# A change to a kernel

A Trainium2 kernel in Tile. Each change is traced through the code before it is run; then its result is given, and at the end why.

## The inputs

From the reference program:

~~~python
D_MODEL = 1024
BATCH = 1
SEQ = 512
DEPTH = 2
DEC_BATCH = 8
DEC_SEQ = 1
PAST_LEN = 2048
PAGE_SIZE = 128
N_A_LAYERS = DEPTH // 2
N_B_LAYERS = DEPTH - N_A_LAYERS
POOL_WINDOWS = (2, 4, 8, 16)
N_POOL_GROUPS = len(POOL_WINDOWS)
POOL_GROUP = D_MODEL // N_POOL_GROUPS
POOL_BUF = max(POOL_WINDOWS) - 1
HEAD_DIM = 64
N_HEADS = D_MODEL // HEAD_DIM
N_KV_HEADS = 4
GROUP = N_HEADS // N_KV_HEADS
KV_DIM = N_KV_HEADS * HEAD_DIM
WINDOW = 128
BLOCK = WINDOW
ROT_DIM = HEAD_DIM // 4
ROPE_THETA = 500000.0
D_FF = 2816
EPS = 1e-5
kernel_name = 'yoco_pool_swa_sink_macaron_step'
_drawn_inputs = setup_inputs
def setup_inputs(seed: int = 0) -> dict:
    key = jax.random.key(seed)
    ks = jax.random.split(key, 20)
    f32 = jnp.float32
    wb = min(WINDOW, PAST_LEN)
    nrm = lambda k, s, sc: jax.random.normal(k, s, f32) * sc
    return {
        'x_prompt': nrm(ks[0], (BATCH, SEQ, D_MODEL), 1.0),
        'x_sample': nrm(ks[1], (DEC_BATCH, DEC_SEQ, D_MODEL), 1.0),
        'state_pool': nrm(ks[2], (N_A_LAYERS, DEC_BATCH, POOL_BUF, D_MODEL), 1.0),
        'cache_k_win': nrm(ks[3], (DEC_BATCH, wb, N_KV_HEADS, HEAD_DIM), 1.0),
        'cache_v_win': nrm(ks[4], (DEC_BATCH, wb, N_KV_HEADS, HEAD_DIM), 1.0),
        'norm_g': 1.0 + nrm(ks[5], (DEPTH, 3, D_MODEL), 0.05),
        'ffn_w_gate': nrm(ks[6], (DEPTH, 2, D_MODEL, D_FF), D_MODEL ** -0.5),
        'ffn_w_up': nrm(ks[7], (DEPTH, 2, D_MODEL, D_FF), D_MODEL ** -0.5),
        'ffn_w_down': nrm(ks[8], (DEPTH, 2, D_FF, D_MODEL), D_FF ** -0.5),
        'pool_w': nrm(ks[9], (N_A_LAYERS, N_POOL_GROUPS, POOL_GROUP, POOL_GROUP), POOL_GROUP ** -0.5),
        'pool_scale': 1.0 + nrm(ks[10], (N_A_LAYERS, D_MODEL), 0.1),
        'kv_norm_g': 1.0 + nrm(ks[11], (D_MODEL,), 0.05),
        'w_kv': nrm(ks[12], (D_MODEL, 2 * KV_DIM), D_MODEL ** -0.5),
        'w_q': nrm(ks[13], (N_B_LAYERS, D_MODEL, N_HEADS * HEAD_DIM), D_MODEL ** -0.5),
        'w_o': nrm(ks[14], (N_B_LAYERS, N_HEADS * HEAD_DIM, D_MODEL), (N_HEADS * HEAD_DIM) ** -0.5),
        'attn_sinks': nrm(ks[15], (N_B_LAYERS, N_HEADS), 0.5),
        'final_norm_g': 1.0 + nrm(ks[16], (D_MODEL,), 0.05),
    }
def setup_inputs(seed=0):
    import zlib
    import numpy as np
    out = dict(_drawn_inputs(seed))
    spreads = {}
    factors = {'attn_sinks': 8.0}
    for name, (base, spread) in spreads.items():
        noise = np.random.default_rng([zlib.crc32(name.encode()), seed]).standard_normal(out[name].shape)
        drawn = base * np.exp(spread * noise) if base else spread * noise
        out[name] = __import__('jax').numpy.asarray(drawn.astype(out[name].dtype))
    for name, factor in factors.items():
        out[name] = (out[name] * factor).astype(out[name].dtype)
    return out
~~~

## The kernel

This version passes the check below. Parts that the changes do not touch are left out, as marked.

~~~python
import math
from contextlib import ExitStack
import numpy as np
import concourse.bass as bass
import concourse.tile as tile
from concourse import mybir
from concourse.masks import make_identity
from concourse._compat import with_exitstack
F32 = mybir.dt.float32
F32R = mybir.dt.float32r
I32 = mybir.dt.int32
AF = mybir.ActivationFunctionType
ALU = mybir.AluOpType
AX = mybir.AxisListType
P = 128
D = 1024
KT = 8
FF = 2816
SP = 512
NS = 8
TOK = SP + NS
TW = TOK + NS
H = TOK // 2
PARTS = (8, 8, 6)
NH = 3
FIRST = 264
NPL = (4, 3, 2, 3)
SEVEN = {(0, 1), (1, 1), (2, 1), (3, 1)}
HD = 64
NB = SP // P
WINS = (2, 4, 8, 16)
EPS = 1e-5
PAST = 2048
NEG = -1.0e30
C_MASK = 0
C_COS = C_MASK + 512
C_SIN = C_COS + TOK
C_SEL = C_SIN + TOK
C_AB = C_SEL + 32
C_CG = C_AB + 2
C_SG = C_CG + TOK
C_END = C_SG + TOK
B_G = 0
B_S = 512
B_T = 520
B_W = 776
PLAN = """
q6 q7 z0 e3 S0 l0 q8 l1 X0 C0 z1 q9 r1 S1 e4 S2 q10 T0 X1 q11 q12 X2 t0 C1 L0 e5 S3 V0 z2 z3 T1
X3 q13 v0 q14 C2 T2 S4 e6 S5 X4 t1 C3 X5 C4 q15 V1 t2 v1 T3 S6 T4 e7 X6 11 r2 t3 C5 C6 S7 V2 t4
V3 v2 v3 10 T5 X7 z4 t5 T6 C7 t6 V4 S8 V5 X8 w0 v4 T7 C8 S9 V6 z5 X9 w1 z6 S10 X10 w2 h0 t7 T8
v5 z7 V7 h1 v6 12 S11 C9 13 t8 v7 X11 C10 w3 T9 V8 h2 20 S12 X12 T10 l2 t9 w4 C11 h3 v8 t10 V9
S13 v9 30 X13 h4 w5 T11 40 V10 v10 S14 C12 41 T12 C13 t11 s1 V11 s3 s2 s0 X14 t12 o0 o1 T13 v11
w6 S15 X15 t13 w7 l3 s4 o2 V12 C14 v12 w8 h5 V13 T14 o3 w9 t14 C15 o4 w10 v13 V14 h6 T15 o5 s6
w11 o6 t15 s5 v14 V15 v15 w12 h7 o7 s7
"""
GATHERS = ((0, 1), (2, 3), (4, 5, 6, 7))
ON_ACT = (2, 1, 1, 0, 1, 2, 2, 1, 0, 2, 0, 2, 0, 0, 1, 0)
ON_POOL = (0, 0, 0, 1, 0, 0, 1, 0, 0, 1, 2, 2, 2, 2, 0, 2)
FILL_T = (0, 0, 0, 0, 0, 0, 2, 1, 0, 0, 1, 0, 0, 0, 0, 0)
FILL_V = (0, 0, 1, 0, 2, 0, 1, 0, 2, 0, 0, 0, 0, 0, 0, 0)
# ... lines 61 to 101 left out
def rows(raw):
    return raw.rearrange("p k c -> p (k c)").rearrange("p (r k c) -> p r k c", r=2, k=KT)
class Weights:
    def __init__(self, nc, rawp, splp, chunks_ahead, ahead):
        self.nc, self.rawp, self.splp = nc, rawp, splp
        self.ca, self.ahead = chunks_ahead, ahead
        self.chunks, self.items = [], []
        self.nl = self.na = self.ns = self.ng = 0
        self.late = None
        self.slow = set()
        self.stop = 10**9
        self.pin = lambda ins: ins
    def chunk(self, *dmas):
        self.chunks.append([list(dmas), None, None])
        return len(self.chunks) - 1
    def piece(self, ch, view):
        self.items.append([ch, view, None])
    def home(self, ch, view, dst):
        self.items.append([ch, view, dst])
    def last(self):
        if self.late is not None:
            self.piece(*self.late)
            self.late = None
    def load(self, i):
        while self.nl <= min(i, len(self.chunks) - 1):
            self.begin(len(self.chunks[self.nl][0]))
            self.nl += 1
    def begin(self, n):
        c = self.chunks[self.nl]
        if c[1] is None:
            c[1] = self.rawp.tile([P, KT, 256], F32, tag="raw", name=f"raw{self.nl}")
        for f in c[0][:n]:
            f(c[1])
        c[0] = c[0][n:]
    def add_up(self, i):
        while self.na <= min(i, len(self.chunks) - 1):
            c = self.chunks[self.na]
            if c[2]:
                c[2](c[1])
            self.na += 1
    def combos(self, ch, again):
        G, V, tmp = self.nc.gpsimd, self.nc.vector, {}
        def blk(raw, r, c):
            return rows(raw)[:, r - 1, 4 * c - 4 : 4 * c, :]
        def loaded(raw):
            s1 = self.splp.tile([P, 4, P], F32, tag="S", name="S", bufs=4)
            tmp[1] = s1
            again(s1)
            G.dma_start(s1, blk(raw, 2, 2), accum_op=ALU.add)
            G.dma_start(blk(raw, 2, 1), blk(raw, 1, 1), accum_op=ALU.add)
        self.chunks[ch][2] = loaded
        def s2(raw):
            V.tensor_tensor(blk(raw, 1, 1), blk(raw, 1, 1), tmp[1], op=ALU.add)
            return blk(raw, 1, 1)
        def s4(raw):
            V.tensor_tensor(blk(raw, 1, 2), blk(raw, 1, 2), blk(raw, 1, 1), op=ALU.add)
            return blk(raw, 1, 2)
# ... lines 159 to 167 left out
    def sums(self, ch, again):
        v = self.combos(ch, again)
        for name in ("A11", "S1"):
            self.piece(ch, v[name])
        self.last()
        for name in ("S2", "A12", "S4", "S3"):
            self.piece(ch, v[name])
        self.late = (ch, v["A22"])
# ... lines 176 to 190 left out
    def _split(self, i):
        nc = self.nc
        while self.ns <= min(i, len(self.items) - 1):
# ... lines 194 to 197 left out
            n = src.shape[1]
            if it[2] is not None:
                dh, dl = it[2]()
                wh = wl = None
            else:
                wh = self.splp.tile([P, 4, P], F32R, tag="wh", name="wh")
                wl = self.splp.tile([P, 4, P], F32R, tag="wl", name="wl")
                dh, dl = wh[:, :n, :], wl[:, :n, :]
            if len(src.shape) == 4:
                dh = dh.rearrange("p k (e d) -> p k e d", e=2)
                dl = dl.rearrange("p k (e d) -> p k e d", e=2)
            pin = self.pin if wh is not None else self.pin_home
            pin(nc.scalar.activation(dh, src, AF.Copy))
            pin(nc.vector.tensor_tensor(dl, src, dh.bitcast(F32), op=ALU.subtract))
            it[2] = (wh, wl)
            held = any(c < it[0] for c, _, _ in self.items[self.ns + 1 : self.ns + 3])
# ... lines 214 to 218 left out
    def get(self):
        self._split(self.ng)
        w = self.items[self.ng][2]
        self.ng += 1
        return w
    def prefetch(self):
        self._split(min(self.ng - 1 + self.ahead, self.stop))
@with_exitstack
def yoco_step(ctx, tc, ins, outs):
# ... lines 228 to 231 left out
    V, S, T = nc.vector, nc.scalar, nc.tensor
    cp = ctx.enter_context(tc.tile_pool(name="cp", bufs=1))
    big = ctx.enter_context(tc.tile_pool(name="big", bufs=8))
    rawp = ctx.enter_context(tc.tile_pool(name="rawp", bufs=3))
    splp = ctx.enter_context(tc.tile_pool(name="splp", bufs=6))
    psp = ctx.enter_context(tc.tile_pool(name="psp", bufs=4, space=bass.MemoryType.PSUM))
    cnt = [0]
    def duo():
        cnt[0] += 1
        return psp.tile([P, 2, 512], F32, tag="ps", name=f"ps{cnt[0]}")
    def ps():
        return duo()[:, 0, :]
    def pair(tags, shape, dtype=F32R):
        return tuple(big.tile(shape, dtype, tag=t, name=t) for t in tags)
    XX, TT, HH = ("xh", "xl"), ("th", "tl"), ("hh", "hl")
    ordered = [False]
    def seq(ins):
        return later(ins) if ordered[0] else ins
    def split(dst, src, scale=None):
        hi, lo = dst
        if scale is None:
            S.activation(hi, src, AF.Copy)
            V.tensor_tensor(lo, src, hi.bitcast(F32), op=ALU.subtract)
        else:
            S.activation(hi, src, AF.Copy, scale=scale)
            V.scalar_tensor_tensor(lo, src, scale, hi.bitcast(F32), op0=ALU.mult, op1=ALU.subtract)
    def later(ins):
        return tc.keep_in_program_order(ins)
    W = Weights(nc, rawp, splp, 2, 5)
    W.pin_home = later
    def ld(dst, src):
        return lambda raw: later(nc.sync.dma_start(dst(raw), src))
    def plain(ch, kt, col):
        n = (kt + 1) // 2
        for k0, k1 in ((0, n), (n, kt)):
            W.piece(ch, lambda raw, k0=k0, k1=k1: raw[:, k0:k1, col : col + P])
            W.last()
    wk = {}
    def last_piece(k, c):
        cols = slice(P, 256) if c == 2 else slice(0, 256)
        o = 0 if c == 2 else P
        def dst():
            if c == 2:
                wk[k] = pair(XX, [P, NH * P])
            return [z[:, o : o + cols.stop - cols.start] for z in wk[k]]
        return (lambda raw: raw[:, k, cols]), dst
    def plan_ffn(l, f):
# ... lines 279 to 281 left out
        t0 = 0
        for pi, n in enumerate(PARTS):
            for j in range(t0, t0 + n):
                c = slice(j * P, (j + 1) * P)
# ... lines 286 to 292 left out
                )
                if j < NPL[2 * l + f]:
                    for k0 in (0, 4):
                        for o in (0, 1):
                            W.piece(ch, lambda raw, k0=k0, o=o: rows(raw)[:, o, k0 : k0 + 4, :])
                else:
                    W.sums(ch, ld(lambda t: t, u3[:, :4, c]))
            if (2 * l + f, pi) in SEVEN:
                tiles = []
                for m in range(0, KT, 2):
# ... lines 303 to 315 left out
            for c in range(4):
                ch = W.chunk(ld(lambda raw, n=n: raw[:, :n, :], d3[:, t0 : t0 + n, c * 256 : (c + 1) * 256]))
                if (l, f) == (1, 1) and t0 + n == sum(PARTS) and c > 1:
                    if c == 2:
                        plain(ch, n, 0)
                    for k in range(n):
                        W.home(ch, *last_piece(k, c))
                    continue
                plain(ch, n, 0)
                plain(ch, n, P)
            t0 += n
    plan_ffn(0, 0)
# ... lines 328 to 369 left out
    ident = cp.tile([P, P], F32, name="ident")
    make_identity(nc, ident)
    ones = cp.tile([P, P], F32, name="ones")
    V.memset(ones, 1.0)
    eps = cp.tile([P, 1], F32, name="eps")
    nc.gpsimd.memset(eps, EPS)
    acc = cp.tile([P, TW], F32, name="acc")
    V.memset(acc[:, TOK:], 0.0)
    x = [cp.tile([P, TOK], F32, name=f"x{k}") for k in range(KT)]
    gT = cp.tile([P, 72], F32, name="gT")
    def gcol(n, k):
        return gT[:, n * 8 + k : n * 8 + k + 1]
    N_KV, N_FIN, N_PS = 6, 7, 8
    r_tok = cp.tile([P, 8], F32, name="r_tok")
    R = cp.tile([P, TOK], F32, name="R")
    def hcols(t, hf):
        return t[:, hf * H : (hf + 1) * H]
    def halves(t):
        return t.rearrange("p (h c) -> p h c", h=2)
    def square(k, pool, tag, order=lambda ins: ins):
        sq = pool.tile([P, TOK], F32, tag=tag, name="sq", bufs=1 if tag == "rp0" else 2)
        order(S.activation(sq, x[k], AF.Square))
        if k == 0:
            order(V.tensor_copy(acc[:, :TOK], sq))
        else:
            order(V.tensor_tensor(acc[:, :TOK], acc[:, :TOK], sq, op=ALU.add))
    pss_ = [None]
    nu = [2]
    def rstd_tok(tiles=(0, P, 2 * P, 3 * P, 400)):
        pss_[0] = duo()
# ... lines 400 to 403 left out
        v, y, t_ = (cp.tile([P, 7], F32, tag=n, name=n)[:, :nt] for n in ("nv", "ny", "nt"))
        later(V.tensor_scalar(v, pss[:, :nt], 1.0 / D, EPS, op0=ALU.mult, op1=ALU.add))
        seq(V.tensor_scalar(y.bitcast(I32), v.bitcast(I32), 1, None, op0=ALU.arith_shift_right))
# ... lines 407 to 412 left out
    def rstd_samples():
        pr2 = pss_[0][:, 0, 8 : 8 + NS]
        seq(T.matmul(pr2, r_tok[:, 4:5].broadcast_to([P, P]), ident[:, 112:120], start=True, stop=True))
        seq(S.copy(R[:, SP:], pr2))
    def rstd_all():
        pr, pr2 = pss_[0][:, 1, :], pss_[0][:, 0, 8 : 8 + NS]
        for t in range(4):
            T.matmul(
                pr[:, t * P : (t + 1) * P], r_tok[:, t : t + 1].broadcast_to([P, P]), ident, start=True, stop=True
            )
        T.matmul(pr2, r_tok[:, 4:5].broadcast_to([P, P]), ident[:, 112:120], start=True, stop=True)
        S.copy(R[:, :SP], pr)
        S.copy(R[:, SP:], pr2)
    def terms(w, xx):
        return ((w[0], xx[0]), (w[0], xx[1]), (w[1], xx[0]))
    def fill(bank, n, pin=seq):
        for _ in range(n):
            pin(T.matmul(bank[:, :P], ones, ones, start=True, stop=True))
    def mm(w, kk, mov, banks, first, last, halves=(0, 1), pin=seq, between=None):
        for i, (a, b) in enumerate(terms(w, mov)):
            for hf in halves:
                ins = T.matmul(
                    banks[:, hf, :H],
                    a[:, kk, :],
                    hcols(b, hf),
                    start=(first and i == 0),
                    stop=(last and i == 2),
                )
                pin(ins)
            if between is not None and i < 2:
                between()
    def mm_tile(mov, banks, prefetch=True):
        nk = len(mov)
        n = (nk + 1) // 2
        for k0, k1 in ((0, n), (n, nk)):
            w = W.get()
            if prefetch:
                W.prefetch()
            for k in range(k0, k1):
                mm(w, k - k0, mov[k], banks, k == 0, k == nk - 1)
    def product(mov, bank, more=False):
        w = W.get()
        W.prefetch()
        for kk in range(4):
            for i, (a, b) in enumerate(terms(w, mov[kk])):
                T.matmul(
                    bank[:, :H],
                    a[:, kk, :],
                    b,
                    start=(not more and kk == 0 and i == 0),
                    stop=(kk == 3 and i == 2),
                    skip_group_check=more,
                )
    def hidden(g, hs):
        hs.take(g)
    class Hidden(list):
        def __init__(self, tags):
            self.tags = tags
        def take(self, g):
            hp = pair(self.tags, [P, TOK])
            split(hp, g)
            self.append(hp)
    class HiddenSums:
        def __init__(self, tmp, mov, tags, n):
            self.tmp, self.mov, self.tags, self.n = tmp, mov, tags, n
            self.b = {q: [] for q in ("B11", "T1", "T2", "B21", "B22", "T3", "T4")}
            self.even = None
        def both(self, z, *names):
            for hf, q in enumerate(names):
                self.b[q].append(tuple(hcols(a, hf) for a in z))
        def more(self, k):
            if k == 0:
                return tuple(splp.tile([P, TOK], F32R, tag="S", name=q, bufs=4) for q in ("ph", "pl"))
            return tuple(self.tmp.tile([P, TOK], F32R, tag=q, name=q, bufs=3) for q in ("ph", "pl"))
        def take(self, g):
            k = len(self.b["T3"])
            if self.even is None:
                b11 = tuple(hcols(z, 1) for z in self.mov[k])
                split(b11, hcols(g, 0))
                self.b["B11"].append(b11)
                t12 = self.tmp.tile([P, TOK], F32, tag="u", name="t12", bufs=nu[0])
                t1 = hcols(t12, 0)
                V.tensor_tensor(t1, hcols(g, 0), hcols(g, 1), op=ALU.subtract)
                z = pair(self.tags, [P, TOK])
                self.both(z, "T1", "T2")
                if 2 * k + 2 == self.n:
                    split(tuple(hcols(a, 0) for a in z), t1)
                self.even = g, t12, z
                return
            (e, t12, z), self.even = self.even, None
            t1, t2 = hcols(t12, 0), hcols(t12, 1)
            t34 = self.tmp.tile([P, TOK], F32, tag="u", name="t34", bufs=nu[0])
            t3, t4 = hcols(t34, 0), hcols(t34, 1)
            V.scalar_tensor_tensor(t2, t1, -1.0, hcols(g, 1), op0=ALU.mult, op1=ALU.subtract)
            if 2 * k + 2 == self.n:
                split(tuple(hcols(a, 1) for a in z), t2)
            else:
                split(z, t12)
            w = pair(self.tags, [P, TOK])
            self.both(w, "B21", "B22")
            split(w, g)
            V.tensor_tensor(t3, hcols(g, 1), hcols(e, 1), op=ALU.subtract)
            V.scalar_tensor_tensor(t4, t2, -1.0, hcols(g, 0), op0=ALU.mult, op1=ALU.subtract)
            v = self.more(k)
            self.both(v, "T3", "T4")
            split(v, t34)
    copied, there = [], [False]
    def known():
        there[0] = True
        while copied:
            copied.pop(0)()
    def plain_tile(tmp, mov, hs, hooks):
        pg, pu = duo(), duo()
        for k0 in (0, 4):
            for banks in (pg, pu):
                w = W.get()
                W.prefetch()
                for k in range(k0, k0 + 4):
                    mm(w, k - k0, mov[k], banks, k == 0, k == KT - 1)
                if hooks:
                    hooks.pop(0)()
        plain_end(tmp, pg, pu, hs)
    def plain_end(tmp, pg, pu, hs):
        g = tmp.tile([P, TOK], F32, tag="g", name="g")
        t = tmp.tile([P, TOK], F32, tag="t", name="t")
        if not there[0]:
            S.copy(halves(g), pg[:, :, :H])
            S.copy(halves(t), pu[:, :, :H])
            def rest():
                V.tensor_tensor(g, g, R, op=ALU.mult)
                S.activation(g, g, AF.Silu)
                V.scalar_tensor_tensor(g, t, -1.0, g, op0=ALU.mult, op1=ALU.mult)
                hidden(g, hs)
            copied.append(rest)
        else:
            V.tensor_tensor(halves(g), pg[:, :, :H], halves(R), op=ALU.mult)
            S.activation(t, g, AF.Silu)
            V.scalar_tensor_tensor(halves(g), pu[:, :, :H], -1.0, halves(t), op0=ALU.mult, op1=ALU.mult)
            hidden(g, hs)
    unfinished = []
    def finish():
        if unfinished:
            unfinished.pop()()
    def strassen_tile(tmp, xx, tt, hs):
        B = lambda src, ks, hf: [tuple(hcols(z, hf) for z in src[k]) for k in ks]
        lo, up = range(4), range(4, 8)
        g = tmp.tile([P, TOK], F32, tag="g", name="g")
        t = tmp.tile([P, TOK], F32, tag="t", name="t")
        sa = tmp.tile([P, TOK], F32, tag="sa", name="sa")
        sb = tmp.tile([P, H], F32, tag="sb", name="sb", bufs=2)
        a, c = duo()[:, 0, :], duo()
        product(B(xx, lo, 0), a)
        S.copy(hcols(sa, 0), a[:, :H])
        product(B(tt, lo, 0), c[:, 1, :])
        S.copy(sb, c[:, 1, :H])
        finish()
        product(B(tt, lo, 1), a, True)
        S.copy(hcols(sa, 1), a[:, :H])
        product(B(xx, up, 0), c[:, 0, :])
        product(B(xx, up, 1), c[:, 1, :], True)
        V.tensor_tensor(halves(g), halves(sa), c[:, :, :H], op=ALU.add)
        V.tensor_tensor(g, g, R, op=ALU.mult)
# ... lines 575 to 577 left out
        def rest():
            V.tensor_tensor(hcols(g, 1), sb, hcols(t, 1), op=ALU.mult)
            product(B(tt, up, 1), a, True)
            V.tensor_tensor(hcols(g, 0), a[:, :H], hcols(t, 0), op=ALU.mult)
            hidden(g, hs)
        unfinished.append(rest)
    def strassen_down(tmp, hs):
        b, st = hs.b, {}
        def head(i):
            a, c = duo()[:, 0, :], duo()
            sa = tmp.tile([P, TOK], F32, tag="sa", name="sa")
            sb = tmp.tile([P, H], F32, tag="sb", name="sb", bufs=2)
            product(b["B11"], a)
            S.copy(hcols(sa, 0), a[:, :H])
            product(b["T1"], c[:, 1, :])
            S.copy(sb, c[:, 1, :H])
            st[i] = a, c, sa, sb
        def second(i):
            a, c, sa, sb = st[i]
            product(b["T2"], a, True)
            S.copy(hcols(sa, 1), a[:, :H])
        def third(i):
            a, c, sa, sb = st[i]
            product(b["B21"], c[:, 0, :])
            product(b["B22"], c[:, 1, :], True)
            u = tmp.tile([P, TOK], F32, tag="u", name="u", bufs=nu[0])
            V.tensor_tensor(halves(u), halves(sa), c[:, :, :H], op=ALU.add)
            V.tensor_tensor(u, u, R, op=ALU.mult)
            V.scalar_tensor_tensor(x[2 * i], u, -0.5, x[2 * i], op0=ALU.mult, op1=ALU.add)
            product(b["T3"], a, True)
            V.tensor_tensor(sb, sb, a[:, :H], op=ALU.add)
        def rest(i):
            a, c, sa, sb = st.pop(i)
            u = tmp.tile([P, TOK], F32, tag="u", name="u", bufs=nu[0])
            V.tensor_tensor(hcols(u, 1), sb, hcols(R, 1), op=ALU.mult)
            product(b["T4"], a, True)
            V.tensor_tensor(hcols(u, 0), a[:, :H], hcols(R, 0), op=ALU.mult)
            V.scalar_tensor_tensor(x[2 * i + 1], u, 0.5, x[2 * i + 1], op0=ALU.mult, op1=ALU.add)
        head(0)
# ... lines 617 to 629 left out
    def sums(tmp, n, tt):
        for k in range(4):
            xa = tmp.tile([P, TOK], F32, tag="sa", name="xa")
            xb = tmp.tile([P, TOK], F32, tag="sa", name="xb")
            for kk, xn in ((k, xa), (k + 4, xb)):
                S.activation(xn, x[kk], AF.Copy, scale=gcol(n, kk))
            t12 = tmp.tile([P, TOK], F32, tag="u", name="t12", bufs=nu[0])
            t34 = tmp.tile([P, TOK], F32, tag="u", name="t34", bufs=nu[0])
            b11, b12, b21, b22 = hcols(xa, 0), hcols(xa, 1), hcols(xb, 0), hcols(xb, 1)
            t1, t2, t3, t4 = hcols(t12, 0), hcols(t12, 1), hcols(t34, 0), hcols(t34, 1)
            later(V.tensor_tensor(t1, b11, b12, op=ALU.subtract))
            V.scalar_tensor_tensor(t2, t1, -1.0, b22, op0=ALU.mult, op1=ALU.subtract)
            tt[k] = pair(TT, [P, TOK])
            split(tt[k], t12)
            yield
            later(V.tensor_tensor(t3, b22, b12, op=ALU.subtract))
            V.scalar_tensor_tensor(t4, t2, -1.0, b21, op0=ALU.mult, op1=ALU.subtract)
            tt[k + 4] = pair(TT, [P, TOK])
            split(tt[k + 4], t34)
            yield
    def ffn(fi, tmp, mov, hooks, tt, tags, after, before_last=None, first=None, by_parts=None, hold=False):
        j = 0
        for pi, n in enumerate(PARTS):
            last = pi == len(PARTS) - 1
            seven = (fi, pi) in SEVEN
            hs = HiddenSums(tmp, mov, tags, n) if seven else Hidden(tags)
            for _ in range(n):
                if j == 0 and first is not None:
                    plain_end(tmp, *first, hs)
                elif j < NPL[fi]:
                    plain_tile(tmp, mov, hs, hooks)
                else:
                    while hooks:
                        hooks.pop(0)()
                    strassen_tile(tmp, mov, tt, hs)
                j += 1
                W.pin = lambda ins: ins
            if seven:
                strassen_down(tmp, hs)
                continue
            nk = (n + 1) // 2
            rest = NH if last and by_parts is not None else 0
            def add(m, bank, hfs):
                c = slice(hfs[0] * H, (hfs[-1] + 1) * H)
                u = tmp.tile([P, TOK], F32, tag="u", name="u", bufs=nu[0])[:, c]
                parts = lambda z: z.rearrange("p (h c) -> p h c", c=H)
                pin = later if last and hold and m == KT - 1 else seq
                pin(V.tensor_tensor(parts(u), bank[:, hfs[0] : hfs[-1] + 1, :H], parts(R[:, c]), op=ALU.mult))
                pin(V.scalar_tensor_tensor(x[m][:, c], u, -0.5, x[m][:, c], op0=ALU.mult, op1=ALU.add))
# ... lines 679 to 682 left out
            for m in (0, 1):
                for k0, k1 in ((0, nk), (nk, n)):
                    w = W.get()
                    for k in range(k0, min(k1, n - 1)):
                        mm(w, k - k0, hs[k], banks[m], k == 0, False)
                    finish()
                late.append((w, m))
            for w, m in late:
                mm(w, n - 1 - nk, hs[n - 1], banks[m], False, True)
            W.prefetch()
            for m in range(KT - rest):
                if m > 1:
                    banks[m] = duo()
                    mm_tile(hs, banks[m])
                add(m, banks[m], (0, 1))
                if last:
                    if hold and m == KT - 1:
                        after(m)
                    if before_last is not None:
                        next(before_last, None)
                    if not hold or m < KT - 1:
                        after(m)
            if rest:
                for _ in range(2 * n):
                    W.get()
                by_parts(hs)
    def ff_pool():
        return tc.tile_pool(name="ff", bufs=2, reuse_waits="tile")
    def deferred(n, tmp, tag, tags, lst, w=TOK, hold=False):
        def f(k):
            z = pair(tags, [P, w])
            if hold and k == KT - 1:
                square(k, tmp, tag, later)
            split(tuple(a[:, :TOK] for a in z), x[k], gcol(n, k))
            lst.append(z)
            if not hold or k < KT - 1:
                square(k, tmp, tag)
        return f
    def start_hooks(tmp, n, tt, late, norm_tok=rstd_tok):
        steps = sums(tmp, n, tt)
        step = lambda: next(steps, None)
        there[0] = False
        none = lambda: None
        def norm():
            norm_tok()
            step()
        def norm_all():
            rstd_all()
            known()
        return [none] * late + [norm, none, norm_all] + [step] * 7
    mov1 = []
    with ff_pool() as tmp:
        xv = x_prompt[0].rearrange("(b p) c -> p b c", p=P)
        xt = {}
        def load_x(eng, c, b2):
            xt[c, b2] = big.tile([P, 2, 256], F32, tag=TT[b2], name="xt")
            later(eng.dma_start(xt[c, b2], xv[:, 2 * b2 : 2 * b2 + 2, c * 256 : (c + 1) * 256]))
        grow = tmp.tile([48, P], F32, tag="g", name="grow")
        grow2 = tmp.tile([24, P], F32, tag="g", name="grow2")
        later(nc.scalar.dma_start(grow, norm_g.rearrange("l n (k p) -> (l n k) p", p=P)))
        xs = [big.tile([NS, 512], F32, tag=t, name="xs") for t in HH]
# ... lines 744 to 748 left out
        warm = cp.tile([P, 1], F32, name="warm")
# ... lines 750 to 757 left out
        W.load(2)
        nc.gpsimd.dma_start(grow2[0:8, :], kv_norm_g.rearrange("(k p) -> k p", p=P))
        nc.gpsimd.dma_start(grow2[8:16, :], final_norm_g.rearrange("(k p) -> k p", p=P))
        nc.gpsimd.dma_start(grow2[16:24, :], pool_scale.rearrange("l (k p) -> (l k) p", p=P))
        sinks = cp.tile([P, 64], F32, name="sinks")
        nsinks = cp.tile([P, 64], F32, name="nsinks")
        sink_s = cp.tile([P, 2], F32, name="sink_s")
        sraw = cp.tile([P, 16], F32, name="sraw")
# ... lines 766 to 771 left out
        def x_tile(k):
# ... lines 773 to 783 left out
            else:
                later(V.tensor_copy(x[k], px))
            later(V.scalar_tensor_tensor(xl, x[k], gcol(0, k), xh.bitcast(F32), op0=ALU.mult, op1=ALU.subtract))
            mov0.append((xh, xl))
        W.pin = later
# ... lines 789 to 793 left out
        for k in range(KT):
            if k == 3:
                ws = [ws[0], ws[1], W.get(), W.get()]
            for o, banks in enumerate(first):
                between = None
                if not (k or o):
                    fill(first[1][:, 0, :], 3, later)
                    between = lambda: fill(first[1][:, 0, :], 1, later)
                mm(ws[k // 4 * 2 + o], k % 4, mov0[k], banks, k == 0, k == KT - 1, pin=later, between=between)
                if not o and k + 2 < KT:
                    x_tile(k + 2)
            if k > 4:
# ... lines 806 to 813 left out
        sel = cp.tile([P, 34], F32, name="sel")
        sts = cp.tile([P, KT, NS], F32, name="sts")
        def pool_prep():
            wp3 = pool_w[0].rearrange("g (k p) c -> p (g k) c", p=P)
            def raw(shape, src):
                r = splp.tile(shape, F32, tag="S", name="pr", bufs=4)
                nc.scalar.dma_start(r, src)
                return r
# ... lines 822 to 837 left out
            for i in range(4):
                prep["w", i] = pair(TT, [P, 2, 256])
                split(prep["w", i], raws[i])
                raws.append(raw([P, 512], bands[:, i, :512]))
                yield
            for i in range(4):
                G = big.tile([P, B_T], F32R, tag="th", name="G")
# ... lines 845 to 848 left out
            for i in range(4):
                S.activation(prep["G", i][:, 512:], raws[8 + i][:, : B_T - 512], AF.Copy)
                bt = big.tile([P, 2, 256], F32R, tag="tl", name="bt")
                split((bt[:, 0, :], bt[:, 1, :]), raws[8 + i][:, B_T - 512 :])
                prep["T", i] = bt
                if i % 2:
                    yield
        after = deferred(1, tmp, "g", XX, mov1, TW, True)
        ffn(0, tmp, mov0, start_hooks(tmp, 0, tt, 2), tt, HH, after, pool_prep(), first, hold=True)
    with tc.tile_pool(name="pm", bufs=2, reuse_waits="tile") as pm:
        for k in range(KT):
            split(tuple(z[:, TOK:TW] for z in mov1[k]), sts[:, k, :])
        tok0 = (0, 128, 256, 384, 400)
        r5 = pm.tile([P, 1], F32, name="r5", bufs=1)
# ... lines 863 to 878 left out
        def zt_evac(views):
            zh = pm.tile([P, 5, 256], F32R, tag="zh", name="zh")
            zl = pm.tile([P, 5, 256], F32R, tag="zl", name="zl")
            for tau in range(5):
                split((zh[:, tau, :], zl[:, tau, :]), views[tau], r_tok[:, tau : tau + 1] if tau < 4 else r5)
            return zh, zl
        def band(gi, zz):
            zh, zl = zz
            Gt, (th, tl) = prep["G", gi], (prep["T", gi][:, 0, :], prep["T", gi][:, 1, :])
            G = lambda c: Gt[:, B_G + c : B_G + c + 256]
            for mi in range(2):
# ... lines 890 to 892 left out
                po, pso = pd[:, 0, :], pd[:, 1, :]
                pl = [(0, zh, th), (0, zl, th), (0, zh, tl), (1, zh, G(0)), (1, zl, G(0))]
                pr = [(1, zh, G(256)), (1, zl, G(256)), (2, zh, G(128)), (2, zl, G(128)), (3, zh, G(0)), (3, zl, G(0))]
                for half, lst in ((0, pl), (1, pr)):
# ... lines 897 to 917 left out
        hx = pm.tile([P, KT, P], F32, name="hx", bufs=1)
# ... lines 919 to 939 left out
        for a in range(2):
# ... lines 941 to 943 left out
            hrow = splp.tile([120, 512], F32, tag="S", name="hrow", bufs=4)
# ... lines 945 to 962 left out
    kvp = ctx.enter_context(tc.tile_pool(name="kvp", bufs=1, space=bass.MemoryType.DRAM))
    kT_kept = [kvp.tile([P, SP], F32, name=f"kT_kept{g}") for g in range(2)]
    v_kept = [kvp.tile([P, 2, 256], F32, name=f"v_kept{b}") for b in range(2)]
    k_new, v_new = (kvp.tile([NS, 256], F32, name=n) for n in ("k_new", "v_new"))
    swap = [i + 8 if i < 8 else i - 8 if i < 16 else i for i in range(32)]
    def rope(out, banks, cosr, sinr, pool, tags):
        n = 1 if tags[0] == "rp0" else 2
        raw = pool.tile([P, TOK], F32, tag=tags[0], name="rp0", bufs=n)
        sw = pool.tile([P, TOK], F32, tag=tags[1], name="rp1", bufs=n)
        S.copy(halves(raw), banks[:, :, :H])
        V.tensor_tensor(out, raw, cosr, op=ALU.mult)
        V.stream_shuffle(sw, raw, swap)
        V.tensor_tensor(sw, sw, sinr, op=ALU.mult)
        V.tensor_tensor(out, out, sw, op=ALU.add)
    mov4 = []
    with ff_pool() as tmp:
# ... lines 979 to 985 left out
        cs = rawp.tile([P, 2, TOK], F32, tag="raw", name="cs")
        nc.scalar.dma_start(cs.rearrange("p a t -> p (a t)"), consts[:, C_COS : C_COS + 2 * TOK])
        def kv_pass(after):
            banks = [duo() for _ in range(2)]
            for k0 in (0, 4):
                ws = [W.get(), W.get()]
                W.prefetch()
                for k in range(k0, k0 + 4):
                    for w, bk in zip(ws, banks):
                        mm(w, k - k0, movk[k], bk, k == 0, k == KT - 1)
                    after(k)
            return banks
        def during_k(k):
            if k == 1:
                rstd_tok()
            if k == 3:
                rstd_all()
        mov3, tt = [], {}
        steps = sums(tmp, 3, tt)
        def during_v(k):
            mov3.append(pair(HH, [P, TOK]))
            split(mov3[k], x[k], gcol(3, k))
            if k >= 4:
                next(steps)
# ... lines 1010 to 1012 left out
        kT = [tmp.tile([P, TOK], F32, tag="ph", name="kT", bufs=3) for g in range(2)]
# ... lines 1014 to 1016 left out
        vT = [tmp.tile([P, TOK], F32, tag="g", name="vT") for g in range(2)]
        for g in range(2):
            V.tensor_tensor(halves(vT[g]), vb[g][:, :, :H], halves(R), op=ALU.mult)
        def outputs():
            win = tmp.tile([P, 256], F32, tag="t", name="win")
# ... lines 1022 to 1026 left out
            knew = tmp.tile([NS, 256], F32, tag="sb", name="knew", bufs=2)
            vnew = tmp.tile([NS, 256], F32, tag="sb", name="vnew", bufs=2)
# ... lines 1029 to 1034 left out
            for b2 in range(2):
# ... lines 1036 to 1040 left out
                vtok = tmp.tile([P, 2, 256], F32, tag="pl", name="vtok", bufs=3)
# ... lines 1042 to 1051 left out
        def attention_prep():
            for i in range(4):
                kc.append(splp.tile([P, 2, 256], F32, tag="S", name="kc", bufs=4))
# ... lines 1055 to 1057 left out
            for i in range(4):
                kept.append(tmp.tile([P, SP], F32, tag="ph" if i < 2 else "pl", name="kept", bufs=3))
# ... lines 1060 to 1082 left out
    with tc.tile_pool(name="at", bufs=2, reuse_waits="tile") as at:
        cst = at.tile([P, 512], F32, name="cst", bufs=1)
        nc.scalar.dma_start(cst, consts[:, C_MASK : C_MASK + 512])
        csq = at.tile([P, 2, TOK], F32, name="csq", bufs=1)
        nc.scalar.dma_start(csq.rearrange("p a t -> p (a t)"), consts[:, C_CG : C_CG + 2 * TOK])
        cosq, sinq = csq[:, 0, :], csq[:, 1, :]
        qz = [at.tile([P, 2, 4, NS], F32, name=f"qz{g}", bufs=1) for g in range(2)]
        for g in range(2):
            nc.gpsimd.memset(qz[g], 0.0)
        nr8 = at.tile([P, NB], F32, name="nr8", bufs=1)
        oS = at.tile([P, KT, NS], F32, name="oS", bufs=1)
        oT, qraw = [], {}
        def q_half(banks, k0):
            w = W.get()
            W.prefetch()
            for k in range(k0, k0 + 4):
                mm(w, k - k0, mov4[k], banks, k == 0, k == KT - 1)
        swap16 = [i + 8 if i % 16 < 8 else i - 8 for i in range(32)]
        turned = {}
        def strips(z):
            return [z[e * 64 : e * 64 + 16, :] for e in range(2)]
        def q_evac(t, banks):
            qraw[t] = big.tile([P, TOK], F32, tag="th", name="qraw")
            later(S.copy(halves(qraw[t]), banks[:, :, :H]))
            s = [t in g for g in GATHERS].index(True)
            t0 = GATHERS[s][0]
            if t == t0:
                turned[s] = at.tile([P, TOK], F32, tag="qT", name="qG", bufs=1)
            for e, rows in enumerate(strips(qraw[t])):
                o = (t - t0) * 32 + e * 16
                later((nc.sync, nc.gpsimd)[e].dma_start(turned[s][o : o + 16, :], rows))
        def q_turn(s):
            r = slice(0, 32 * len(GATHERS[s]))
            G = turned[s][r, :]
            sw = at.tile([P, TOK], F32, tag="rp0", name="rp1", bufs=1)[r, :]
# ... lines 1118 to 1128 left out
        def q_split(t):
            qq[t] = pair(XX, [P, SP])
            split(qq[t], qraw[t][:, :SP])
            for e in range(2):
                rows = slice(e * 64, e * 64 + 64)
                nc.gpsimd.tensor_copy(qz[t // 4][rows, e, t % 4, :], qraw[t][rows, SP:])
        class Unit:
            def __init__(self, t, h):
                self.t, self.h = t, h
                self.bs = (2 * h, 2 * h + 1)
# ... lines 1139 to 1152 left out
            def softmax(self):
                c0 = self.t * 8 + self.h * 4
                nm, self.den = (at.tile([P, 4], F32, tag=n, name=n) for n in ("nm", "den"))
                sm = at.tile([P, 2, TOK], F32, tag="sm", name="sm", bufs=3)
# ... lines 1157 to 1184 left out
            def scale(self):
                den = self.den
                seq(V.reciprocal(den, den))
                for i in range(4):
                    p_ = self.sms[i][:, : 256 if self.bs[i // 2] else P]
                    if i < ON_POOL[2 * self.t + self.h]:
                        seq(nc.gpsimd.tensor_scalar(p_, p_, den[:, i : i + 1], None, op0=ALU.mult))
                    elif i >= 4 - ON_ACT[2 * self.t + self.h]:
                        seq(S.activation(p_, p_, AF.Copy, scale=den[:, i : i + 1]))
                    else:
                        seq(V.tensor_scalar(p_, p_, den[:, i : i + 1], None, op0=ALU.mult))
# ... lines 1196 to 1210 left out
            def turn_split(self):
                both = self.both
                for bi, b in enumerate(self.bs):
                    n = 512 if b else 256
                    pp = pair(XX, [P, 512])
                    split(tuple(z[:, :n] for z in pp), both[:, bi, :n])
                    self.pts.append(pp)
# ... lines 1218 to 1242 left out
            def values_out(self):
                po = self.po
                po3 = po.rearrange("p (b e q) -> p b e q", b=2, e=2)
                if self.h == 0:
                    oT.append(big.tile([P, SP], F32, tag="th", name="oT"))
                for e in range(2):
                    rows = slice(e * 64, e * 64 + 64)
                    dst = oT[self.t][rows, self.bs[0] * P : (self.bs[1] + 1) * P].rearrange("p (b q) -> p b q", b=2)
                    seq(S.copy(dst, po3[rows, :, e, :]))
        qb, qq = {}, {}
        def q_part(t, h):
            if h == 0:
                qb[t] = duo()
            q_half(qb[t], 4 * h)
# ... lines 1257 to 1260 left out
        for t in range(3):
            q_part(t, 0)
            if t == 1:
                seq(V.tensor_scalar(nr8, r_tok[:, :NB], -0.125, None, op0=ALU.mult))
                rstd_samples()
                rs8 = at.tile([P, NS], F32, name="rs8", bufs=1)
# ... lines 1267 to 1273 left out
        prT = at.tile([P, P], F32, name="prT", bufs=1)
        sT = at.tile([P, P], F32, name="sT", bufs=1)
# ... lines 1276 to 1290 left out
        def sample_softmax():
            pd = ps()
            seq(T.transpose(pd[:, :P], sT, ident))
            smx = at.tile([P, 4], F32, name="smx", bufs=1)
            pr = at.tile([P, P], F32, name="pr", bufs=1)
# ... lines 1296 to 1303 left out
        def sample_turn(pr):
            pk = ps()
            seq(T.transpose(pk[:, :P], pr, ident))
            seq(V.tensor_copy(prT, pk[:, :P]))
        def sample_values(b0):
            pk = ps()
            for b in range(b0, b0 + 4):
                for g in range(2):
                    c0 = b * 16 + g * 8
                    o = pk[:, c0 - b0 * 16 : c0 - b0 * 16 + 8]
                    seq(T.matmul(o, vc[0][:, b, g * P : (g + 1) * P], prT[:, c0 : c0 + 8], start=True, stop=True))
            pO5 = pk[:, :64].rearrange("p (b t e i) -> p e t i b", b=4, t=2, e=2)
            for e in range(2):
                rows = slice(e * 64, e * 64 + 64)
                for g in range(2):
                    seq(V.tensor_copy(oS[rows, g * 4 : g * 4 + 4, b0 : b0 + 4], pO5[rows, e, g, :, :]))
        def o_split():
            t = len(mov5)
            z = pair(HH, [P, TOK])
            split(tuple(a[:, :SP] for a in z), oT[t])
            mov5.append(z)
        def o_samples(t):
            split(tuple(a[:, SP:TOK] for a in mov5[t]), oS[:, t, :])
        parts = {}
        def o_part(m, k0, halves_=(0, 1), after=None):
            if m not in parts:
                parts[m] = duo(), W.get()
            bank, w = parts[m]
            W.prefetch()
            for k in range(k0, k0 + 4):
                mm(w, k - k0, mov5[k], bank, k == k0, k == k0 + 3, halves_)
            if halves_[-1] == 1:
                seq(V.tensor_tensor(halves(x[m]), bank[:, :, :H], halves(x[m]), op=ALU.add))
                del parts[m]
                if after is not None:
                    after(m)
        pr_s, vc = [], []
        def load_values():
            vc.append(rawp.tile([P, NS, 256], F32, tag="raw", name="vc"))
            later(nc.sync.dma_start(vc[0], cache_v.rearrange("b s g d -> s b (g d)")))
            nc.gpsimd.dma_start(vc[0][0:1], v_new)
        def w_load(n):
            W.load(o_chunk + n)
        def w_split(n):
            if n == 8:
                W.ca = 2
            W._split(o_piece + n)
# ... lines 1351 to 1382 left out
    with ff_pool() as tmp:
# ... lines 1384 to 1386 left out
        xgs, waiting = {}, []
        A, L = slice(FIRST, FIRST + P), slice(FIRST + P, TOK)
        toks = (slice(0, P), slice(P, 2 * P), A, L)
        E = slice(FIRST - P, FIRST)
        def square_sums(pb, tks):
            for i, tk in enumerate(tks):
                seq(T.matmul(pb[:, 256 + i : 257 + i], acc[:, tk], ones[:, 0:1], start=True, stop=True))
            return pb[:, 256 : 256 + len(tks)]
        def turn(k):
# ... lines 1396 to 1401 left out
            def out(one, other):
                if k % 4 == 0:
                    yt.append(rawp.tile([P, 4, 512], F32, tag="raw", name="yt"))
                    ys.append(big.tile([P, 512], F32, tag=XX[k // 4], name="ys"))
                cols = slice((k % 4) * P, (k % 4 + 1) * P)
                src = pa.rearrange("p (t c) -> p t c", t=4)
                seq(one(yt[k // 4][:, :n, cols], src[:, :n, :]))
                seq(other(ys[k // 4][:, cols], pb[:, :P]))
# ... lines 1410 to 1412 left out
        def scaled(k, c):
            if k not in xgs:
                xgs[k] = tmp.tile([P, TOK], F32, tag=("t", "sa")[k % 2], name="xg")
            seq(S.activation(xgs[k][:, c], x[k][:, c], AF.Copy, scale=gcol(N_FIN, k)))
        def final_after(k):
            square(k, tmp, "g")
            scaled(k, slice(0, TOK))
            if k == 1:
                later(S.activation(warm, ones[:, 0:1], AF.Sqrt))
            waiting.append(k)
            W.ahead += 2
            if len(waiting) > 2:
                k = waiting.pop(0)
                turn(k)(*engines[k % 2])
        rh = tmp.tile([P, 2], F32, name="rh", bufs=1)
        gB = big.tile([P, NH * P], F32, tag="hh", name="gB")
        def norm_tok():
            rstd_tok((0, P, 2 * P, 3 * P, 400, A.start, L.start))
            later(V.tensor_scalar(rh, r_tok[:, 5:7], -0.5, None, op0=ALU.mult))
        nv, ny, nt, rr = (tmp.tile([P, 8], F32, name=n, bufs=1) for n in ("fv", "fy", "ft", "fr"))
        g_fin = final_norm_g.rearrange("(o c) -> o c", o=1)[:, (KT - NH) * P :].broadcast_to([P, NH * P])
        def newton(c, *between):
            v, y, t_ = nv[:, c], ny[:, c], nt[:, c]
            others = iter(between)
            seq(V.reciprocal(y, y))
            next(others, lambda: None)()
            seq(V.tensor_tensor(t_, y, y, op=ALU.mult))
            next(others, lambda: None)()
            seq(V.scalar_tensor_tensor(t_, t_, -0.5, v, op0=ALU.mult, op1=ALU.mult))
            next(others, lambda: None)()
            seq(V.scalar_tensor_tensor(rr[:, c], t_, 1.5, y, op0=ALU.add, op1=ALU.mult))
        def scale(y, r, on_act):
            r = rr[:, r : r + 1]
            if on_act:
                seq(S.activation(y, y, AF.Copy, scale=r))
            else:
                seq(V.tensor_scalar(y, y, r, None, op0=ALU.mult))
        def store(t, a):
            cols = slice(a * 512, (a + 1) * 512)
            n = P if t < 3 else P - NS
            seq(nc.sync.dma_start(y_prompt[0, toks[t].start : toks[t].start + n, cols], yt[a][:n, t, :]))
            if t == 3:
                seq(nc.scalar.dma_start(y_sample[:, 0, cols], yt[a][n:, t, :]))
        def tail(hs):
# ... lines 1457 to 1460 left out
            for i, tk in enumerate((A, L)):
# ... lines 1462 to 1464 left out
                old.append(big.tile([P, NH * P], F32, tag=XX[i], name="old"))
                seq((S.copy, V.tensor_copy)[i](old[i], pd[:, : NH * P]))
            def products(j):
                bank = ps()[:, :FIRST]
                for k in range(n):
                    for i, (a, b) in enumerate(terms(wk[k], hs[k])):
                        a = a[:, j * P : (j + 1) * P]
                        seq(T.matmul(bank, a, b[:, c], start=(k + i == 0), stop=(k == n - 1 and i == 2)))
                return bank
            def turned_round(tk):
                bank = ps()[:, : NH * P]
                for k in range(n):
                    for i, (a, b) in enumerate(terms(wk[k], hs[k])):
                        seq(T.matmul(bank, b[:, tk], a, start=(k + i == 0), stop=(k == n - 1 and i == 2)))
                return bank
            def add(j, bank):
                m = KT - NH + j
                u = tmp.tile([P, TOK], F32, tag="u", name="u", bufs=nu[0])[:, c]
                seq(V.tensor_tensor(u, bank, R[:, c], op=ALU.mult))
                seq(V.scalar_tensor_tensor(x[m][:, c], u, -0.5, x[m][:, c], op0=ALU.mult, op1=ALU.add))
                sq = tmp.tile([P, TOK], F32, tag="g", name="sq")
                seq(S.activation(sq[:, c], x[m][:, c], AF.Square))
                scaled(m, c)
                return lambda: seq(V.tensor_tensor(acc[:, c], acc[:, c], sq[:, c], op=ALU.add))
            def finished(i, bank):
                z = big.tile([P, NH * P], F32, tag="hl", name="z")
                seq(V.scalar_tensor_tensor(z, bank, rh[:, i : i + 1], old[i], op0=ALU.mult, op1=ALU.add))
                sq = tmp.tile([P, TOK], F32, tag="g", name="sq")[:, : NH * P]
                s = nt[:, 6 + i : 7 + i]
                seq(S.activation(sq, z, AF.Square, scale=1.0 / 32, accum_out=s))
                o = slice(3 + i, 4 + i)
                seq(S.activation(ny[:, o], s, AF.Sqrt, bias=nv[:, o]))
                return z, lambda: seq(V.tensor_tensor(nv[:, o], nv[:, o], s, op=ALU.add))
            def scaled_z(i, z):
                seq(
                    V.scalar_tensor_tensor(
                        yt[1][:, 2 + i, P:], z, rr[:, 3 + i : 4 + i], gB, op0=ALU.mult, op1=ALU.mult
                    )
                )
# ... lines 1504 to 1532 left out
            def first(t):
                scale(yt[0][:, t, :], t, False)
                store(t, 0)
                scale(yt[1][:, t, :], t, True)
                store(t, 1)
# ... lines 1538 to 1556 left out
        ffn(3, tmp, mov6, start_hooks(tmp, 5, tt, 1, norm_tok), tt, HH, final_after, by_parts=tail)
_INS = ['x_prompt', 'x_sample', 'state_pool', 'cache_k_win', 'cache_v_win', 'norm_g', 'ffn_w_gate', 'ffn_w_up',
        'ffn_w_down', 'pool_w', 'pool_scale', 'kv_norm_g', 'w_kv', 'w_q', 'w_o', 'attn_sinks', 'final_norm_g']
_OUTS = [((1, 512, 1024), 'float32'), ((8, 1, 1024), 'float32'), ((1, 1, 15, 1024), 'float32'),
         ((1, 8, 15, 1024), 'float32'), ((1, 128, 4, 64), 'float32'), ((1, 128, 4, 64), 'float32'),
         ((8, 128, 4, 64), 'float32'), ((8, 128, 4, 64), 'float32')]
def kernel(**inputs):
# ... lines 1564 to 1571 left out
    for name, a in given.items():
        arrays[f"in_{name}_dram"] = a
        args.append(nc.dram_tensor(f"in_{name}_dram", a.shape, mybir.dt.from_np(a.dtype), kind="ExternalInput").ap())
    outs = []
    for i, (shape, dtype) in enumerate(_OUTS):
        dt = mybir.dt.from_np(np.dtype(dtype))
        outs.append(nc.dram_tensor(f"out_{i}_dram", shape, dt, kind="ExternalOutput").ap())
# ... lines 1579 to 1583 left out
~~~

## The check

Each version is built for the chip and then run in the instruction-level simulator with its race detector on. The run must end, and the outputs must be finite and agree with the reference within bounds. A version can fail by a data race, a semaphore race, a deadlock, NaN or inf, wrong values, a read of memory that it has not written, or a refusal by the build. The simulator fills memory that was never written with NaN and refuses most reads of bytes that still belong to an earlier tile. Tile gives a tile its slot at its first write; tiles of one tag take their slots in the order in which the code first writes them, while other ready work may be reordered; a deadlock over slots is found when the kernel is built.

## Change 1, to the kernel above

~~~diff
--- before.py
+++ after.py
@@ -25,7 +25,7 @@
 NH = 3
 FIRST = 264
 NPL = (4, 3, 2, 3)
-SEVEN = {(0, 1), (1, 1), (2, 1), (3, 1)}
+SEVEN = {(f, p) for f in range(4) for p in (0, 1)}
 HD = 64
 NB = SP // P
 WINS = (2, 4, 8, 16)
@@ -473,8 +473,9 @@
             split(hp, g)
             self.append(hp)
     class HiddenSums:
-        def __init__(self, tmp, mov, tags, n):
+        def __init__(self, tmp, mov, tags, n, plain):
             self.tmp, self.mov, self.tags, self.n = tmp, mov, tags, n
+            self.plain, self.kept = plain, None
             self.b = {q: [] for q in ("B11", "T1", "T2", "B21", "B22", "T3", "T4")}
             self.even = None
         def both(self, z, *names):
@@ -488,30 +489,38 @@
             k = len(self.b["T3"])
             if self.even is None:
                 b11 = tuple(hcols(z, 1) for z in self.mov[k])
+                self.b["B11"].append(b11)
+                if 2 * k < self.plain - 1:
+                    if self.kept is None:
+                        self.kept = tuple(self.tmp.tile([P, TOK], F32R, tag=q, name=q, bufs=3) for q in ("ph", "pl"))
+                    b11 = tuple(hcols(z, k) for z in self.kept)
+                elif self.kept is not None:
+                    for i in range(k):
+                        for z, c in zip(self.mov[i], self.kept):
+                            nc.gpsimd.dma_start(hcols(z, 1), hcols(c, i))
+                    self.kept = None
                 split(b11, hcols(g, 0))
-                self.b["B11"].append(b11)
-                t12 = self.tmp.tile([P, TOK], F32, tag="u", name="t12", bufs=nu[0])
-                t1 = hcols(t12, 0)
-                V.tensor_tensor(t1, hcols(g, 0), hcols(g, 1), op=ALU.subtract)
+                t1 = hcols(g, 0)
+                V.tensor_tensor(t1, t1, hcols(g, 1), op=ALU.subtract)
                 z = pair(self.tags, [P, TOK])
                 self.both(z, "T1", "T2")
                 if 2 * k + 2 == self.n:
                     split(tuple(hcols(a, 0) for a in z), t1)
-                self.even = g, t12, z
+                self.even = g, z
                 return
-            (e, t12, z), self.even = self.even, None
-            t1, t2 = hcols(t12, 0), hcols(t12, 1)
+            (e, z), self.even = self.even, None
+            t1, t2 = hcols(e, 0), hcols(e, 1)
             t34 = self.tmp.tile([P, TOK], F32, tag="u", name="t34", bufs=nu[0])
             t3, t4 = hcols(t34, 0), hcols(t34, 1)
+            V.tensor_tensor(t3, hcols(g, 1), t2, op=ALU.subtract)
             V.scalar_tensor_tensor(t2, t1, -1.0, hcols(g, 1), op0=ALU.mult, op1=ALU.subtract)
             if 2 * k + 2 == self.n:
                 split(tuple(hcols(a, 1) for a in z), t2)
             else:
-                split(z, t12)
+                split(z, e)
             w = pair(self.tags, [P, TOK])
             self.both(w, "B21", "B22")
             split(w, g)
-            V.tensor_tensor(t3, hcols(g, 1), hcols(e, 1), op=ALU.subtract)
             V.scalar_tensor_tensor(t4, t2, -1.0, hcols(g, 0), op0=ALU.mult, op1=ALU.subtract)
             v = self.more(k)
             self.both(v, "T3", "T4")
@@ -652,7 +661,7 @@
         for pi, n in enumerate(PARTS):
             last = pi == len(PARTS) - 1
             seven = (fi, pi) in SEVEN
-            hs = HiddenSums(tmp, mov, tags, n) if seven else Hidden(tags)
+            hs = HiddenSums(tmp, mov, tags, n, NPL[fi] if pi == 0 else 0) if seven else Hidden(tags)
             for _ in range(n):
                 if j == 0 and first is not None:
                     plain_end(tmp, *first, hs)
~~~

### Trace

1. The diff, in order.
 - `SEVEN` goes from part 1 of each ffn to parts 0 and 1. It selects the branch in `plan_ffn` and `HiddenSums`/`strassen_down` in `ffn`.
 - `HiddenSums.__init__` gains `plain` and `kept`.
 - `take`, even call: `B11` is recorded first. For early k the split goes to `kept` (tmp tags `ph`/`pl`, bufs=3, F32R), and later gpsimd DMAs copy it to `hcols(mov[i], 1)`. `t12` (tag `u`) is gone and t1 is written over half 0 of g.
 - `take`, odd call: t2 overwrites half 1 of e, with t3 computed earlier.
 - `ffn` passes `NPL[fi]` for part 0, otherwise 0.

2. Do weight pieces and consumers still agree in part 0? Both sides test the same set: `if (2 * l + f, pi) in SEVEN` and `seven = (fi, pi) in SEVEN`. The down plan's body is partly left out, as is the end of `strassen_down`. Part 1 also has n=8 and is followed by a later part, so its late A22 piece crosses into the next part's first strassen tile; the 0 to 1 boundary has the same form. The row offset t0 is in left-out lines and no printed line contradicts it. `strassen_down` consumes through `b` and `product`, independent of pi.

3. Signs in a mixed part. `plain_end` gives g = -t·silu, and the printed strassen path fed the same `Hidden` list in part 0 before. Part 1 already sent strassen hidden tiles through `strassen_down`. Both kinds therefore share one sign, and the factors -0.5 and 0.5 hold for either.

4. Which mov halves are still read? `mm` in a plain tile reads both halves of all eight mov. `strassen_tile` visibly reads `B(xx, lo, 0)`, `B(xx, up, 0)`, `B(xx, up, 1)`, so half 1 of mov[0..3] is dead once plain tiles end. Would an even take overwrite it too early?
 - plain=4: k=0 gives 0<3, kept; k=1 gives 2<3, kept in half 1; k=2 gives 4<3 false, so copies i=0,1, then mov[2] directly. k=3 finds `kept` None.
 - plain=3: k=0 kept (0<2). k=1 (tile 2, the last plain one) is direct and copies i=0. Its take follows its own matmuls in the code.
 - plain=2: k=0 kept (0<1), k=1 copies i=0.
 - Part 1: plain=0, 0<-1 false, `kept` None, so the old behaviour.
 `kept` has two halves and k never exceeds 1 there. The indices close.

5. Deferred takes in ffn 0. Hooks are none, none, norm, none, norm_all. Tile 0 is `first` and pops none; tile 1 pops two; tile 2 pops norm and none; tile 3 pops norm_all after its k0=0 half. `known()` then runs tiles 0, 1, 2 while tile 3 still needs mov[4..7]. Takes 0 and 2 write only `kept`, so tile 3's operands and any reordered matmul are untouched. Each copy of half 1 comes after the plain matmuls in the code, so Tile records the WAR edge. The copies also precede the `b["B11"]` product, which names the same mov views: a recorded RAW edge.

6. Is the DMA legal? Source and destination are F32R, [128, 260], SBUF to SBUF, dim 0 being partitions. The Trainium skill's DMA page says a float32r destination always casts and that a cast is SWDGE only; the copy is on `nc.gpsimd`. The value was already rounded by `split`, so hi stays hi. Source and destination are distinct tiles, with no accumulate. `nc` is the name the surrounding closures use.

7. Slots of `ph`/`pl`. Part 0 writes kept, then more(1), more(2), more(3): four tiles over three slots. For plain=4 kept is last read at k=2, before more(2); for plain 3 or 2 at k=1, before more(1). more(3) waits only for those copies, which need plain matmuls and splits, all earlier. In ffn 2, `kT` holds two `ph` and `vtok` takes `pl`; kept fits the third slot and their readers belong to output work. The exact place of `outputs` is left out; nothing printed makes it depend on a hidden tile.

8. Tag `g`, bufs=2, under deferral. In ffn 0, g2's first write (`S.copy`) needs g0 released. Previously rest(0) alone would free it; now e is held until take of tile 1. Does take 1 need g2? It needs g0, g1, R, one `u`, `S` slots and HH pairs. g0 and g1 occupy the two slots, so both exist. R comes from `rstd_all` on the pss duo.

 PSUM: tiles 0 and 1 fill four duos. Their `S.copy` into g0/t0 and g1/t1 free them; tile 2 takes two, pss one, tile 3's pg the fourth, and tile 3's pu needs one of these back. R's matmuls write pss, which has its slot, and do not follow pu as data. These matmuls carry no pin, so they may go ahead. No cycle closes.

9. Tag `u`: norm's step writes sums' t12; take 1 writes t34 in the other slot; sums' t34 is first written afterwards. The even take no longer holds a `u` through to the odd take, so pressure falls. The pinned `later` V operations of sums wait only for earlier tiles.

10. Tag `S`, bufs=4: more(0) holds two from take 1 until T3/T4. Weight combos hold one per chunk; at `known()` the lookahead of five pieces reaches chunk 4, perhaps 5, hence at most four. `pool_prep` draws S only through `before_last`, in the last part, after both Strassen parts release theirs. HH/XX: two pairs per k, four k, eight slots: exactly the eight part 0 used as `Hidden`.

11. In-place arithmetic. Even: `split(b11, hcols(g, 0))` reads before t1 overwrites half 0. Odd: t3 = g1 - e1 is issued before t2 overwrites e1; t2 = -t1 - g1; `split(z, e)` then reads t1 and t2; t4 = -t2 - g0. For the last k, half 0 of z is split early and half 1 here. Same values as before. The output exactly aliases its input, elementwise, fp32 two-input; the Trainium skill's vector page warns of partial overlap only in a 2-port mode, which tensor_tensor lacks, and here the overlap is exact.

12. Part 1 overwrites half 1 of mov[0..3] after part 0's `product(b["B11"])`, in program order, so that WAR edge exists. x is changed by `strassen_down` only after every sums step has run. Extra Strassen rounding acts on hi/lo split fp32 products, a small growth. No pool gains a tag or a slot.

13. Weighing: no fault found. The riskiest access is the gpsimd copy from `kept` into mov half 1; `if 2 * k < self.plain - 1` and its place after the plain matmuls close it. Remaining doubt lies in slot order around deferred tiles and in left-out planning lines. Forecast: it passes.

Verdict before the run: it passes the check (chance of passing: 77 in 100).

### Result

The version passed the check. It also gave the right result on a Trainium2 chip.

## Why change 1 passed

A near version deadlocked:

~~~text
DeadlockException: Deadlock detected!
Tile xa_704 (needed by I-706, InstActivation from kernel.py::645) is waiting for a slot of tag 'sa' of pool 'ff' (bufs=2); all of that tag's slots are held by xa_526, xb_527.
Tile t34_628 (needed by I-636, InstTensorTensor from kernel.py::524) is waiting for a slot of tag 'u' of pool 'ff' (bufs=2); all of that tag's slots are held by t12_530, t12_621.
Tile g_757 (needed by I-759, InstTensorTensor from kernel.py::558) is waiting for a slot of tag 'g' (without tag= or offset=, a tile's tag is its name) of pool 'ff' (bufs=2); all of that tag's slots are held by g_415, g_573.
[cut]
~~~

From that version to this one:

~~~diff
--- before.py
+++ after.py
@@ -501,26 +501,25 @@
                     self.kept = None
                 split(b11, hcols(g, 0))
-                t12 = self.tmp.tile([P, TOK], F32, tag="u", name="t12", bufs=nu[0])
-                t1 = hcols(t12, 0)
-                V.tensor_tensor(t1, hcols(g, 0), hcols(g, 1), op=ALU.subtract)
+                t1 = hcols(g, 0)
+                V.tensor_tensor(t1, t1, hcols(g, 1), op=ALU.subtract)
                 z = pair(self.tags, [P, TOK])
                 self.both(z, "T1", "T2")
                 if 2 * k + 2 == self.n:
                     split(tuple(hcols(a, 0) for a in z), t1)
-                self.even = g, t12, z
+                self.even = g, z
                 return
-            (e, t12, z), self.even = self.even, None
-            t1, t2 = hcols(t12, 0), hcols(t12, 1)
+            (e, z), self.even = self.even, None
+            t1, t2 = hcols(e, 0), hcols(e, 1)
             t34 = self.tmp.tile([P, TOK], F32, tag="u", name="t34", bufs=nu[0])
             t3, t4 = hcols(t34, 0), hcols(t34, 1)
+            V.tensor_tensor(t3, hcols(g, 1), t2, op=ALU.subtract)
             V.scalar_tensor_tensor(t2, t1, -1.0, hcols(g, 1), op0=ALU.mult, op1=ALU.subtract)
             if 2 * k + 2 == self.n:
                 split(tuple(hcols(a, 1) for a in z), t2)
             else:
-                split(z, t12)
+                split(z, e)
             w = pair(self.tags, [P, TOK])
             self.both(w, "B21", "B22")
             split(w, g)
-            V.tensor_tensor(t3, hcols(g, 1), hcols(e, 1), op=ALU.subtract)
             V.scalar_tensor_tensor(t4, t2, -1.0, hcols(g, 0), op0=ALU.mult, op1=ALU.subtract)
             v = self.more(k)
~~~

The tightest place is tag `u` of pool `ff`, two slots, while ffn 0's deferred takes run. The `norm` hook has run one step of `sums`, whose `t12` is still read by `V.scalar_tensor_tensor(t4, t2, -1.0, b21, ...)` in the next step. That step comes after `norm_all`, hence after `known()`.

In the near version, take 0 inside `known()` put its own `t12` into the second slot and held it for take 1. Take 1 then needed a third slot for `t34`. The message prints this: `t34_628` waits while `u` is held by `t12_530` and `t12_621`. Reading `t12_530` as the one from `sums` is likely. Its release lies behind take 1 in first-write order. The waits on `sa` and `g` fit as consequences: `xa_704` needs a later `sums` step, and `g_757` needs a hidden tile released.

In this version `t1 = hcols(g, 0)` and `t1, t2 = hcols(e, 0), hcols(e, 1)` use the hidden tile itself. Take 1's `t34` gets the second slot and frees it after `split(v, t34)`. Moving t3 before t2 keeps e's half 1 readable. The original kernel had the same `t12`, but only in part 1, after every `sums` step had run. The rule comes from the tag's slot count, first-write order and the message.

The trace in hindsight. The forecast was right; step 9 decided it, though it never said that `sums` holds its `t12` until its next step.

Step 5 is false: "tile 1 pops two; tile 2 pops norm and none; tile 3 pops norm_all". The hook pop stands inside `for banks in (pg, pu)`, so each tile pops four: tile 1 none, none, norm, none; tile 2 `norm_all` first. "runs tiles 0, 1, 2" is therefore tiles 0 and 1, and the tile still unfinished at `known()` is tile 2, not "tile 3"; its operands are safe for the reason given, since take 0 writes only `kept` and take 1 writes no mov half.

Step 8 inherits it: "g2's first write (`S.copy`)" is `V.tensor_tensor`, as the message's `g_757` suggests, and "tile 2 takes two, pss one" reverses the order, since pss is asked for in tile 1.

Step 10's lookahead count was a guess. Steps 2 and 7 leaned on left-out lines. The pass settles the slot doubts.

To carry over. When a helper that keeps a temporary between two calls is moved to an earlier phase, count at each deferred call every live tile of its tag, including those a paused generator will read again, and check the hook count against the loop's indentation.
